# A change to a kernel

A Trainium2 kernel in raw Bass. Each change is traced through the code before it is run; then its result is given, and at the end why.

## The inputs

From the reference program:

~~~python
D_MODEL = 1024
BATCH = 1
SEQ = 256
DEPTH = 1
NSA_HEADS = 8
NSA_KV_HEADS = 2
NSA_GROUP = NSA_HEADS // NSA_KV_HEADS
NSA_HEAD_DIM = 128
CMP_BLOCK = 32
CMP_STRIDE = 16
CMP_HIDDEN = 256
SEL_BLOCK = 64
SEL_TOPK = 16
WINDOW = 512
NSA_Q_BLOCK = 64
MLA_HEADS = 8
MLA_Q_RANK = 384
MLA_KV_RANK = 256
MLA_NOPE_DIM = 128
MLA_ROPE_DIM = 64
MLA_QK_DIM = MLA_NOPE_DIM + MLA_ROPE_DIM
MLA_V_DIM = 128
MLA_Q_BLOCK = 128
D_FF = 2816
CONV_WIDTH = 3
ROPE_THETA = 10000.0
NORM_EPS = 1e-6
NEG_INF = -1e30
SEL_FORCE = 1e9
W_NSA_Q = NSA_HEADS * NSA_HEAD_DIM
W_NSA_KV = NSA_KV_HEADS * NSA_HEAD_DIM
IN_SPLITS = (W_NSA_Q,
             W_NSA_KV, W_NSA_KV,
             W_NSA_KV, W_NSA_KV,
             W_NSA_KV, W_NSA_KV,
             3 * NSA_HEADS,
             MLA_Q_RANK, MLA_KV_RANK,
             MLA_ROPE_DIM,
             2 * D_MODEL)
IN_WIDTH = sum(IN_SPLITS)
IN_OFFSETS = tuple(int(v) for v in np.cumsum(IN_SPLITS)[:-1])
DEPTH_2 = 2
N_ODD = DEPTH_2 // 2
def setup_inputs(seed=0):
    out = dict(first_inputs(seed))
    for name, value in second_inputs(seed + 1).items():
        if name != "x":
            out[name + "_2"] = value
    return out
def setup_inputs(seed=0):
    import zlib
    import numpy as np
    out = dict(_drawn_inputs(seed))
    spreads = {}
    factors = {'attn_norm': 7.677,
     'nsa_q_norm': 8.0,
     'nsa_kc_norm': 8.0,
     'nsa_ks_norm': 8.0,
     'nsa_kw_norm': 8.0,
     'cmp_k_pe': 3.802,
     'mla_cq_norm': 8.0,
     'mla_ckv_norm': 8.0,
     'mla_q_norm': 8.0,
     'mla_k_norm': 8.0,
     'b_conv': 39.477,
     'b_pw1_2': 52.765,
     'ln_b_2': 121.58,
     'b_pw2_2': 71.248,
     'ffn_norm': 8.0,
     'cmp_v_pe': 2.955,
     'norm_mix_pre_2': 11.499,
     'norm_mix_post_2': 27.969,
     'norm_ffn_pre_2': 13.598,
     'norm_ffn_post_2': 27.461,
     'b_dw_2': 34.159,
     'ln_g_2': 40.904,
     'b_forget_2': 8.0}
    for name, (base, spread) in spreads.items():
        noise = np.random.default_rng([zlib.crc32(name.encode()), seed]).standard_normal(out[name].shape)
        drawn = base * np.exp(spread * noise) if base else spread * noise
        out[name] = __import__('jax').numpy.asarray(drawn.astype(out[name].dtype))
    for name, factor in factors.items():
        out[name] = (out[name] * factor).astype(out[name].dtype)
    return out
~~~

## The kernel

This version passes the check below. Parts that the changes do not touch are left out, as marked.

~~~python
import numpy as np
import concourse.bass as bass
from concourse import mybir
F32 = mybir.dt.float32
F32R = mybir.dt.float32r
ACT = mybir.ActivationFunctionType
ALU = mybir.AluOpType
AX = mybir.AxisListType.X
D, S = 1024, 256
NF = 22
NEG = -1e30
EPS = 1e-6
def _param_table():
    names = [("attn_norm", 8), ("ffn_norm", 8), ("b_ada", 48), ("c", 8), ("nsa_q_norm", 1), ("nsa_kc_norm", 1),
             ("nsa_ks_norm", 1), ("nsa_kw_norm", 1), ("q_sw", 1), ("ks_sw", 1), ("kw_sw", 1),
# ... lines 16 to 22 stand in the diff
        out[n] = (at, k)
        at += k
    return out, at
PT_, NPAR = _param_table()
CT_ = {}
NCON = 0
for _n, _k in [("ident", 128), ("ones_lo", 128), ("ones_hi", 128), ("perm64", 128), ("perm32", 128),
               ("cos", 256), ("sin", 256), ("cosr", 256), ("sinr", 256), ("mask2", 256), ("tri", 256),
# ... lines 31 to 36 stand in the diff
    "uq": [(3, 512)] * 3, "ukv": [(2, 1024)] * 2, "wo": [(8, 256)] * 4,
    "up": [(8, 256)] * 22, "down": [(8, 256), (8, 256), (6, 256)] * 4,
    "win2": [(8, 256)] * 12, "wf2": [(8, 8)], "wout2": [(8, 256)] * 4,
    "f0": [(8, 256)] * 22, "g0": [(8, 256), (8, 256), (6, 256)] * 4,
    "pw1": [(8, 256)] * 8, "pw2": [(8, 256)] * 4,
# ... lines 42 to 85 left out
    def hit(self, *key):
        self.n += self.step
        assert self.value.setdefault(key, self.n) == self.n, key
        return self.sem
class Count:
    def _op(self, *a, **k):
# ... lines 92 to 98 stand in the diff
    def take(self, reader):
        self.i = (self.i + 1) % len(self.bufs)
        old, self.free[self.i] = self.free[self.i], reader
        return self.bufs[self.i], old
# ... lines 103 to 108 left out
def build(nc, ins, out):
    place = [-(-nc.sbuf_base // 64) * 64]
    def sb(name, shape, dt=F32):
        n = 4
        for k in shape[1:]:
            n *= k
        at, place[0] = place[0], place[0] + -(-n // 32) * 32
        return nc.alloc_sbuf_tensor_at(name, shape, dt, offset=at)
    def pair(name, nch):
        return sb(name + "_h", [128, nch, 256], F32R), sb(name + "_l", [128, nch, 256], F32R)
    par, con = sb("par_sb", [128, NPAR]), sb("con_sb", [128, NCON])
    X = sb("X", [128, 8, 256])
    ones, epst = sb("ones", [128, 128]), sb("epst", [128, 8])
# ... lines 122 to 124 left out
    H = pair("H", 8)
    sqt = [sb(f"sq{i}", [128, 512]) for i in range(2)]
    rst = [sb(f"rst{i}", [128, 512]) for i in range(2)]
    tm = [sb(f"tm{i}", [128, 512]) for i in range(4)]
# ... lines 129 to 136 left out
    place[0] = phase
# ... lines 138 to 147 left out
    place[0] = late
# ... lines 149 to 153 left out
    place[0] = attn
# ... lines 155 to 159 left out
    place[0] = attn
# ... lines 161 to 163 left out
            [sb(f"soft{i}", [128, 8]) for i in range(3)])
    ptc = [rst[1][:, 0:256], rst[1][:, 256:512]]
    place[0] = phase
    Mt = sb("Mt", [128, 8, 256])
# ... lines 168 to 173 stand in the diff
    fv = sb("fv", [128, 2, 8, 128])
    lf, lt1, lt2 = sb("lf", [128, 2, 8]), sb("lt1", [128, 2, 8]), sb("lt2", [128, 2, 8])
    ctok = sb("ctok", [128, 2, 8])
    nlb = [sb(f"nlb{i}", [128, 2, 128]) for i in range(2)]
    soft_f = ([sb(f"P{i}", [128, 384])[:] for i in range(3)], [sb(f"PT{i}", [128, 384])[:] for i in range(2)],
              [sb(f"smf{i}", [128, 8]) for i in range(3)])
# ... lines 180 to 191 stand in the diff
    def sig(name, step=1):
        s = Sig(nc.alloc_semaphore(name), step)
        sigs.append(s)
        return s
    par_in, x_in, con_in, cw2_in = (sig(n, 16) for n in ("par_in", "x_in", "con_in", "cw2_in"))
    raw_in = [sig(f"raw_in{r}", 16) for r in range(NR)]
    stored = sig("stored", 16)
    w_hi, w_lo, unit = sig("w_hi"), sig("w_lo"), sig("unit")
    const_set, c_exp, c_silu = sig("const_set"), sig("c_exp"), sig("c_silu")
    ada_sum, ada_row, ada_col, mod_set = sig("ada_sum"), sig("ada_row"), sig("ada_col"), sig("mod_set")
    sq_set, stat, rs_ln, rs = sig("sq_set"), sig("stat"), sig("rs_ln"), sig("rs")
    n_mul, n_hi, n_lo = sig("n_mul"), sig("n_hi"), sig("n_lo")
    zeroed, tab_set = sig("zeroed"), sig("tab_set")
# ... lines 205 to 211 left out
    m_sq, m_stat, m_nope, m_rope = sig("m_sq"), sig("m_stat"), sig("m_nope"), sig("m_rope")
    gt_exp, gt_set = sig("gt_exp"), sig("gt_set")
    cmp_sc, cmp_max, cmp_p, cmp_w = sig("cmp_sc"), sig("cmp_max"), sig("cmp_p"), sig("cmp_w")
    score, smax, sneg, sexp, snorm = sig("score"), sig("smax"), sig("sneg"), sig("sexp"), sig("snorm")
    turned, t_copy, pv, o_set = sig("turned"), sig("t_copy"), sig("pv"), sig("o_set")
    x_dve, x_pool, mt_mul = sig("x_dve"), sig("x_pool"), sig("mt_mul")
    u_id, u_conv, u_silu, u_mul, u_rn = sig("u_id"), sig("u_conv"), sig("u_silu"), sig("u_mul"), sig("u_rn")
# ... lines 219 to 227 stand in the diff
    def cc(name, a=0, b=None):
        o, k = CT_[name]
        return con[:, o + a:o + (k if b is None else b)]
    def v2(t):
        return t.rearrange("p (k t) -> p k t", t=256)
    def bc2(t, n=2):
        return t.unsqueeze(1).to_broadcast([128, n, 256])
# ... lines 235 to 245 left out
    def parts(key):
        _, nk, w = off[key]
        return nk, w, ((0, (nk + 1) // 2 * w), ((nk + 1) // 2 * w, nk * w))
    def split_hi(act, key):
        j = SAT[key]
        for half, (a, b) in enumerate(parts(key)[2]):
# ... lines 252 to 255 left out
            act.activation(whi[j % NS][:, a:b], raw_of(key)[:, a:b], ACT.Copy).then_inc(w_hi.hit(key, half), 1)
    def split_lo(dve, key):
        j = SAT[key]
        for half, (a, b) in enumerate(parts(key)[2]):
            dve.wait_ge(*w_hi(key, half))
            dve.tensor_tensor(wlo[j % NS][:, a:b], raw_of(key)[:, a:b], whi[j % NS][:, a:b].bitcast(F32),
                              ALU.subtract).then_inc(w_lo.hit(key, half), 1)
# ... lines 263 to 271 left out
    G, M = Ring(banks[0:3]), Ring(banks[3:7])
    where = Places(banks[0])
    bank7 = [()]
    def mm_fm(pe, key, act, ready, bank, col, k0=0, start=True, stop=True, by_k=False, done=None, k_range=None,
              m_range=(0, 1)):
        nk, w, _ = parts(key)
# ... lines 278 to 283 left out
        for n, (m, kt) in enumerate(steps):
# ... lines 285 to 290 left out
            for i, (a, b) in enumerate(PR):
                ins_ = pe.matmul(bank[:, m * 256:(m + 1) * 256], wt[a][:, kt * w + col + m * 128:kt * w + col + m * 128 + 128],
                                 act[b][:, k0 + kt, :], start=kt == 0 and i == 0 and start and (m == 0 or not fold),
                                 stop=kt == nk - 1 and i == 2 and stop, skip_group_check=fold)
            if n == len(steps) - 1 and done:
                ins_.then_inc(done, 1)
    def mm_tm(pe, key, act, ready, bank, col, width, done):
        nk, w, _ = parts(key)
        j = SAT[key]
        wt = (whi[j % NS], wlo[j % NS])
        for t in range(2):
            for kt in range(nk):
# ... lines 303 to 306 left out
                for i, (a, b) in enumerate(PR):
                    ins_ = pe.matmul(bank[:, t * width:(t + 1) * width], act[b][:, kt, t * 128:(t + 1) * 128],
                                     wt[a][:, kt * w + col:kt * w + col + width], start=kt == 0 and i == 0,
                                     stop=kt == nk - 1 and i == 2)
        ins_.then_inc(done, 1)
# ... lines 312 to 315 left out
    sq_ring, zt_ring, rst_ring, tm_ring = Ring(sqt), Ring(zts), Ring(rst), Ring(tm)
    def square(act, src, st, p, ready, n=512, bias=None):
        buf, old = sq_ring.take(stat(st, p))
        if old:
            act.wait_ge(*old)
        if ready:
            act.wait_ge(*ready)
        where["sq", st, p] = buf
        act.activation(buf[:, 0:n], src, ACT.Square).then_inc(sq_set.hit(st, p), 1)
    def stat_pe(pe, st, p, src, n, first, last, ready, reader=None):
        pe.wait_ge(*ready)
        if first and bank7[0]:
            pe.wait_ge(*bank7[0])
        for j in range(n):
            ins_ = pe.matmul(banks[7][:, 0:256], ones[:], src[:, j * 256:(j + 1) * 256], start=first and j == 0,
                             stop=last and j == n - 1)
        ins_.then_inc(stat.hit(st, p), 1)
        if last:
            bank7[0] = reader or rs_ln(st)
    def rstd(act, st, ready, dim, src, to, n=256, eps=0, free=()):
        act.wait_ge(*ready)
        if free:
            act.wait_ge(*free)
        act.activation(to[:, 0:n], src, ACT.Ln, bias=epst[:, eps:eps + 1], scale=1.0 / dim).then_inc(rs_ln.hit(st), 1)
        act.wait_ge(*rs_ln(st))
        act.activation(to[:, 0:n], to[:, 0:n], ACT.Exp, scale=-0.5).then_inc(rs.hit(st), 1)
    def temp(dve, key, reader):
        buf, old = tm_ring.take(reader)
        if old:
            dve.wait_ge(*old)
        where[key] = buf
        return buf
# ... lines 348 to 351 left out
    def norm_hi(act, gen, k, to, add=None, used=()):
# ... lines 353 to 360 left out
    def norm_lo(dve, gen, k, to, add=None):
        dve.wait_ge(*n_hi(gen, k))
        x = where["tm", gen, k]
        if add is None:
            dve.tensor_tensor(to[1][:, k, :], x[:, 0:256], to[0][:, k, :].bitcast(F32),
                              ALU.subtract).then_inc(n_lo.hit(gen, k), 1)
        else:
            dve.scalar_tensor_tensor(out=to[1][:, k, :], in0=x[:, 0:256], scalar=add,
                                     in1=to[0][:, k, :].bitcast(F32), op0=ALU.add,
                                     op1=ALU.subtract).then_inc(n_lo.hit(gen, k), 1)
    def ada_mm_pe(pe, u):
        b, old = G.take(ada_row(u))
# ... lines 373 to 379 left out
        for kt in range(8):
            ins_ = pe.matmul(b[0:1, 0:256], cs[:, kt:kt + 1], r[:, kt * 256:kt * 256 + 256], start=kt == 0, stop=kt == 7)
        ins_.then_inc(unit.hit("ada", u), 1)
    def ada_row_act(act, u):
# ... lines 384 to 386 left out
        act.activation(rows[u % 4][0:1, :], where["ada", u][0:1, 0:256], ACT.Copy).then_inc(ada_row.hit(u), 1)
# ... lines 388 to 390 left out
        b, old = G.take(mod_set(u))
# ... lines 392 to 413 left out
    def ada_sums_pe(pe, u):
        b, old = G.take(mod_set(u))
# ... lines 416 to 420 left out
        for m in range(2):
            for j in range(2):
                ins_ = pe.matmul(b[:, m:m + 1], x[:, j * 256 + m * 128:j * 256 + m * 128 + 128], ones[:, 0:1], start=j == 0,
                                 stop=j == 1)
        ins_.then_inc(ada_col.hit(u), 1)
# ... lines 426 to 439 left out
        b, old = G.take(z_copy("kc"))
# ... lines 441 to 451 left out
    def head_act(act):
        act.preload_act_table_set("natural_log_exp_and_others")
        act.wait_ge(*par_in())
        act.activation(ce[:], pc("c", 0, 8), ACT.Exp, scale=-1.0).then_inc(c_exp.hit(), 1)
# ... lines 456 to 469 left out
    def tail_dve(dve, j):
# ... lines 471 to 473 left out
        dve.scalar_tensor_tensor(out=gmod[:, 2 * j:2 * j + 2], in0=mod[:, 8 + 2 * j:10 + 2 * j], scalar=1.0,
                                 in1=pc("attn_norm", 2 * j, 2), op0=ALU.add, op1=ALU.mult).then_inc(n_mul.hit("g", j), 1)
        if j == 0:
            dve.wait_ge(*rs("x0"))
        dve.wait_ge(*n_mul("g", j))
        for k in (2 * j, 2 * j + 1):
            norm_mul(dve, "A", k, X, gmod[:, k:k + 1], rst[0])
        for k in (2 * j, 2 * j + 1):
            norm_lo(dve, "A", k, H, add=mod[:, k:k + 1])
# ... lines 483 to 488 stand in the diff
        dve.tensor_scalar(ce[:], ce[:], 1.0, None, ALU.add).then_inc(c_silu.hit(0), 1)
        dve.wait_ge(*c_silu(0))
        dve.reciprocal(ce[:], ce[:]).then_inc(c_silu.hit(1), 1)
        dve.wait_ge(*c_silu(1))
        dve.tensor_tensor(cs[:], pc("c", 0, 8), ce[:], ALU.mult).then_inc(c_silu.hit(2), 1)
# ... lines 494 to 506 left out
    def head_copy_act(act, name, key):
        b = where[key]
        buf, old = zt_ring.take(rope_set(name))
# ... lines 510 to 513 left out
        act.activation(buf[:], b[:], ACT.Copy).then_inc(z_copy.hit(name), 1)
# ... lines 515 to 520 left out
    def head_pe2(pe, name):
        pm, old = M.take(rope_b(name))
# ... lines 523 to 526 left out
        pe.matmul(pm[:], cc("perm64"), where["z", name][:], start=True, stop=True).then_inc(perm_done.hit(name), 1)
# ... lines 528 to 535 left out
        buf, old = rst_ring.take(rope_set(name))
        where["r", name] = buf
        rstd(act, name, ones_done(name), 128, where["sm", name][:], buf, n=512, free=old)
    def rope_dve(dve, name, z, zs, C, S_, dst, n, r=None):
        a, b = (v2(temp(dve, ("rope", i, name), rope_set(name))[:])[:, 0:n, :] for i in range(2))
        dve.tensor_tensor(a, z, bc2(C, n), ALU.mult).then_inc(rope_a.hit(name), 1)
        dve.wait_ge(*perm_done(name))
        dve.tensor_tensor(b, zs, bc2(S_, n), ALU.mult).then_inc(rope_b.hit(name), 1)
# ... lines 544 to 546 left out
        else:
            dve.tensor_tensor(a, a, b, ALU.add).then_inc(rope_ab.hit(name), 1)
            dve.wait_ge(*rope_ab(name))
            dve.wait_ge(*rs(name))
            dve.tensor_tensor(dst, a, r, ALU.mult).then_inc(rope_set.hit(name), 1)
    def head_dve2(dve, name):
        dve.wait_ge(*z_copy(name))
        if name == "kc":
            dve.wait_ge(*con_in())
            C, S_ = cc("cos"), cc("sin")
        else:
            t = tabs["q" if name[0] == "q" else name]
            dve.wait_ge(*tab_set("q" if name[0] == "q" else name))
            C, S_ = t[0][:], t[1][:]
        rope_dve(dve, name, v2(where["z", name][:]), v2(where["pm", name][:]), C, S_, DST[name], 2,
                 None if name == "kc" else v2(where["r", name][:]))
    def cmp_pe(pe, nm, ui):
# ... lines 564 to 567 left out
        key = (nm + "1", ui)
        pe.wait_ge(*raw_ready(key))
        for j in range(8):
            jj = ui * 8 + j
            ins_ = pe.matmul(banks[7][0:30, 0:256], xb[kv][:, jj, :], raw_of(key)[:, j * 256:j * 256 + 256], start=jj == 0,
                             stop=jj == 31)
        ins_.then_inc(unit.hit(*key), 1)
        if ui == 3:
            bank7[0] = cmp_row(kv)
    def cmp_row_act(act, kv):
        act.wait_ge(*unit(("ck1", "cv1")[kv], 3))
        act.activation(hrow[kv][:], banks[7][0:30, 0:256], ACT.Copy).then_inc(cmp_row.hit(kv), 1)
    def hidden_pe(pe, kv):
        b, old = M.take(cmp_hid(kv, 2))
# ... lines 582 to 586 left out
        pe.transpose(b[:, 32:62], hrow[kv][:, 128:256], cc("ident")[0:30, 0:30]).then_inc(cmp_turn.hit(kv), 1)
    def hid_z(kv):
        return where["hid", kv][:, 0:64].rearrange("p (m n) -> p m n", n=32)[:, :, 0:30]
    def hidden_act(act, kv):
        act.wait_ge(*cmp_turn(kv))
        act.activation(hid[2 * kv + 1][:], hid_z(kv), ACT.Exp, scale=-1.0).then_inc(cmp_exp.hit(kv), 1)
# ... lines 593 to 601 left out
        b, old = G.take(cmp_set("k"))
# ... lines 603 to 610 left out
        buf, old = sq_ring.take(ones_done("kcmp"))
# ... lines 612 to 617 left out
        sm, old = M.take(rs_ln("kcmp"))
# ... lines 619 to 624 left out
        buf, old = rst_ring.take(cmp_set("k"))
# ... lines 626 to 629 left out
        dve.scalar_tensor_tensor(out=kcn[:], in0=where["key"][:, 0:30], scalar=pc("nsa_kc_norm"),
                                 in1=where["r", "kcmp"][:, 0:30], op0=ALU.mult, op1=ALU.mult).then_inc(cmp_set.hit("k"), 1)
    def value_pe(pe):
        b, old = G.take(cmp_set("v"))
# ... lines 634 to 637 left out
        for g in range(2):
            for m in range(2):
                ins_ = pe.matmul(b[0:15, g * 128:(g + 1) * 128], hid[2][:, m, g * 15:(g + 1) * 15],
# ... lines 641 to 647 left out
    def gemm_pe(pe, key, act, ready, reader, by_k=False):
        b, old = G.take(reader)
        if old:
            pe.wait_ge(*old)
        where[key] = b
        mm_fm(pe, key, act, ready, b, 0, by_k=by_k, done=unit.hit(*key))
# ... lines 654 to 708 left out
    def windows_pool(pool, kv, pe_):
        for g in range(2):
            for jj in range(2):
# ... lines 712 to 714 left out
                ins_ = pool.tensor_tensor(dst, src, pb, ALU.add)
# ... lines 716 to 732 left out
        for n, key, k0, m in (("vs", ("win", 8), 0, 3), ("vw", ("win", 9), 3, 2)):
# ... lines 734 to 740 left out
        b, old = G.take(gt_exp())
# ... lines 742 to 745 left out
        pm, old = M.take(rope_b("kr"))
# ... lines 747 to 758 left out
        for half in range(4):
# ... lines 760 to 773 left out
        for half in range(4):
# ... lines 775 to 781 left out
    def mla_stat_pe(pe, n, p, rsq, ones2):
        sm, old = M.take(rs_ln(n, p))
# ... lines 784 to 787 left out
        sq = where["msq", n, p]
        for j in range(2):
            pe.matmul(sm[:, j * 256:j * 256 + 256], ones[:], sq[:, j * 256:j * 256 + 256], start=True, stop=False)
            ins_ = pe.matmul(sm[:, j * 256:j * 256 + 256], cc(ones2[j]), rsq, start=False, stop=True)
        ins_.then_inc(m_stat.hit(n, p), 1)
    def mla_sq_act(act, n, p, nope):
        buf, old = sq_ring.take(m_stat(n, p))
# ... lines 795 to 799 left out
        buf, old = rst_ring.take(m_rope(n, p))
        where["r", n, p] = buf
        key = (n, p)
# ... lines 803 to 808 left out
    def latent_act(act):
# ... lines 810 to 813 left out
        for n, key, dst, lat, k0, m in (("vs", ("win", 8), vs, cqn, 0, 3), ("vw", ("win", 9), vw, ckvn, 3, 2)):
# ... lines 815 to 826 left out
        act.activation(gtmp[:], where["wg", 0][:, 0:48].rearrange("p (t g) -> p t g", g=24), ACT.Exp,
                       scale=-1.0).then_inc(gt_exp.hit(), 1)
# ... lines 829 to 837 left out
        for half in range(4):
# ... lines 839 to 851 left out
        for half in range(4):
# ... lines 853 to 862 left out
        for n, key, lat, k0, m, gn in (("vs", ("win", 8), cqn, 0, 3, "mla_cq_norm"),
                                       ("vw", ("win", 9), ckvn, 3, 2, "mla_ckv_norm")):
# ... lines 865 to 885 left out
        for half in range(4):
# ... lines 887 to 890 left out
        for half in range(4):
# ... lines 892 to 897 left out
        key = ("mq", p)
# ... lines 899 to 932 left out
        def __init__(self, name, lhs, rhs, vals, scale, gate=None, mask=None, start=True, stop=True, cmp=None, done=None):
# ... lines 934 to 1114 left out
        free = list(M.free)
# ... lines 1116 to 1187 left out
        dve.tensor_scalar(mod[:, 16:24], mod[:, 16:24], 0.5, None, ALU.mult).then_inc(mod_set.hit("half"), 1)
# ... lines 1189 to 1193 left out
        b, old = G.take(reader)
        if old:
            pe.wait_ge(*old)
        where[name, c] = b
# ... lines 1198 to 1228 left out
        buf, old = rst_ring.take(n_mul(gen, 7))
# ... lines 1230 to 1244 left out
    def up_act(act):
        act.wait_ge(*mod_set(19))
        norm8_act(act, "F", "wo", adds=lambda k: mod[:, 24 + k:25 + k], used=unit("wo", 3))
        for c in range(NF):
# ... lines 1249 to 1255 left out
            for m in range(2):
                act.activation(w[:, m, :], z[:, m, :], ACT.Identity, bias=pc("b_conv", 2 * c + m),
                               scale=pc("w_conv", (2 * c + m) * 3 + 2)).then_inc(u_id.hit(c, m), 1)
# ... lines 1259 to 1276 left out
        dve.tensor_tensor(gl[1][:, c, :], where["tm", n, c][:, 0:256], gl[0][:, c, :].bitcast(F32), ALU.subtract).then_inc(
            g_lo.hit(n, c), 1)
# ... lines 1279 to 1339 left out
    def project_act(act, name, nk3=False, bias=None, free=()):
        act.preload_act_table_set("natural_log_exp_and_others")
        for c in range(4):
            last = (name, 3 * c + 2) if nk3 else (name, c)
# ... lines 1344 to 1375 left out
        buf, old = rst_ring.take(mt_mul(name, 7))
# ... lines 1377 to 1446 left out
        key = ("win2", i)
# ... lines 1448 to 1455 left out
    def fox_act(act, i):
        key = ("win2", i)
# ... lines 1458 to 1468 left out
        else:
            if i == 8:
                act.wait_ge(*zeroed("fk"))
            for m in range(2):
                for e in range(2):
                    rw = slice(64 * e, 64 * e + 64)
                    ins_ = act.activation(fk[rw, 2 * (k + m) + e, :], b[rw, m * 256:(m + 1) * 256], ACT.Copy)
            ins_.then_inc(ev_act.hit("fk", i - 8), 1)
    def fox_dve(dve, i):
        key = ("win2", i)
# ... lines 1479 to 1486 left out
        else:
# ... lines 1488 to 1490 left out
            for e in range(2):
                src = z.rearrange("p t (a e d) -> p t a e d", e=2, d=64)[:, :, :, e, :]
                dst = fv[:, :, h0:h0 + 4, :].rearrange("p t (a e) d -> p t a e d", e=2)[:, :, :, e, 64 * e:64 * e + 64]
                for t in range(2):
                    ins_ = dve.tensor_copy(dst[:, t], src[:, t])
# ... lines 1496 to 1499 left out
        dve.tensor_scalar(x, gct[:, kk, :], pc("short", kk * 3 + 2), None, ALU.mult).then_inc(f_conv.hit(kk, 0), 1)
        for s in (1, 2):
            dve.wait_ge(*f_conv(kk, s - 1))
            dve.scalar_tensor_tensor(out=x[:, s:256], in0=gct[:, kk, 0:256 - s], scalar=pc("short", kk * 3 + 2 - s),
                                     in1=x[:, s:256], op0=ALU.mult, op1=ALU.add).then_inc(f_conv.hit(kk, s), 1)
# ... lines 1505 to 1522 left out
    def mask_pe(pe, h):
        if not 0 <= h < 8:
            return
        b, old = G.take(f_mask(h))
# ... lines 1527 to 1532 left out
        pe.matmul(b[:, 128:256], n2[:, 1, :], cc("tri", 0, 128), start=False, stop=True, skip_group_check=True).then_inc(
            f_cum.hit(h), 1)
    def mix0_pe(pe):
        for i in range(6, 12):
            fox_pe(pe, i)
        b, old = G.take(f_lf(0))
# ... lines 1539 to 1543 left out
        b, old = M.take(f_one("ct"))
# ... lines 1545 to 1550 left out
        pe.matmul(b[:, 8:16], cc("tri", 0, 128), lf[:, 1, :], start=False, stop=True).then_inc(f_cum.hit("ct"), 1)
# ... lines 1552 to 1556 left out
        free = list(M.free)
# ... lines 1558 to 1560 left out
    def mix0_act(act):
# ... lines 1562 to 1568 left out
        act.activation(lt2[:], lt2[:], ACT.Exp, scale=-1.0).then_inc(f_one.hit("exp"), 1)
        act.wait_ge(*f_lf(1))
        act.activation(lt2[:], lt2[:], ACT.Ln).then_inc(f_one.hit("ln"), 1)
        fox_act(act, 0)
        act.wait_ge(*f_cum("ct"))
        act.activation(ctok[:], where["ct"][:, 0:16].rearrange("p (t h) -> p t h", t=2), ACT.Copy).then_inc(f_one.hit("ct"), 1)
        def done(j):
# ... lines 1576 to 1580 left out
            act.activation(buf[:, 0:256], OB[:, 0:256], ACT.Copy).then_inc(ev_act.hit("fox", p), 1)
            where["yx", p] = buf
            act.wait_ge(*ev_act("fox", p))
            act.activation(yc[0][:, 4 + p, :], buf[:, 0:256], ACT.Copy).then_inc(n_hi.hit("Y", 4 + p), 1)
# ... lines 1585 to 1591 left out
    def mix0_dve(dve):
# ... lines 1593 to 1602 left out
        dve.wait_ge(*f_one("ln"))
        dve.scalar_tensor_tensor(out=lf[:], in0=lt1[:], scalar=0.0, in1=lt2[:], op0=ALU.min, op1=ALU.subtract).then_inc(
# ... lines 1605 to 1610 left out
        def done(j):
            p = j.done[1]
            dve.wait_ge(*n_hi("Y", 4 + p))
            dve.tensor_tensor(yc[1][:, 4 + p, :], where["yx", p][:, 0:256], yc[0][:, 4 + p, :].bitcast(F32),
                              ALU.subtract).then_inc(n_lo.hit("Y", 4 + p), 1)
# ... lines 1616 to 1619 left out
                short_dve(dve, SHORT_AT.index(n))
        jobs_dve(dve, FOX, soft_f, fill, lambda h: mask_dve(dve, h), done)
        project_dve(dve, "wout2")
    def mix0_pool(pool):
# ... lines 1624 to 1657 stand in the diff
            if old:
                act.wait_ge(*old)
# ... lines 1660 to 1749 stand in the diff
        latent_pe(pe)
        attn_pe(pe)
        wo_pe(pe)
# ... lines 1753 to 1780 left out
        buf, old = rst_ring.take(mt_mul("g1", 7))
# ... lines 1782 to 1815 left out
    def sp_program(sp):
        sp.dma_start(par[:], ins["par"]).then_inc(par_in.hit(), 16)
        for i, key in enumerate(ORDER):
            if i == 2:
                sp.dma_start(X[:].rearrange("p k t -> p (k t)"), ins["x"]).then_inc(x_in.hit(), 16)
            if i == 12:
                sp.dma_start(con[:], ins["con"]).then_inc(con_in.hit(), 16)
            if i == 14:
# ... lines 1824 to 1829 stand in the diff
            src = ins[key[0]][o:o + 128 * nk * w].rearrange("(p f) -> p f", p=128)
            sp.dma_start(raw[i % NR][:, 0:nk * w], src).then_inc(raw_in[i % NR].hit(i // NR), 16)
        for k in range(8):
            sp.wait_ge(*x_new("g1", k, None))
            sp.dma_start(out[:, k * 256:(k + 1) * 256], X[:, k, :]).then_inc(stored.hit(k), 16)
        sp.wait_ge(*stored(7))
# ... lines 1836 to 1856 left out
def _consts():
    f = np.float32
    c = np.zeros((128, NCON), f)
    def put(n, a):
        o, k = CT_[n]
        c[:, o:o + k] = a
    p = np.arange(128)
    put("ident", np.eye(128))
    put("ones_lo", (p < 64).astype(f)[:, None] * np.ones((1, 128), f))
    put("ones_hi", (p >= 64).astype(f)[:, None] * np.ones((1, 128), f))
    for n, h in (("perm64", 64), ("perm32", 32)):
        m = np.zeros((128, 128), f)
        m[p ^ h, p] = 1.0
        put(n, m)
    pos = np.arange(S, dtype=f)
    for cn, sn, dim in (("cos", "sin", 128), ("cosr", "sinr", 64)):
        half = dim // 2
        inv = (f(10000.0) ** (-np.arange(half, dtype=f) * f(2.0) / f(dim))).astype(f)
        ang = (pos[:, None] * inv[None, :]).astype(f)
        co, si = np.cos(ang).T, np.sin(ang).T
        idx = p % half
        sign = np.where(p % dim < half, -1.0, 1.0).astype(f)[:, None]
        put(cn, co[idx])
        put(sn, si[idx] * sign)
    q = p[:, None]
    k = p[None, :]
    put("mask2", np.concatenate([np.zeros((128, 128)), np.where(k <= q, 0.0, NEG)], 1))
    put("tri", np.concatenate([(q <= k).astype(f), np.ones((128, 128))], 1))
    n = np.arange(15)
    ok = np.stack([(16 * n[None, :] + 31) <= (p[:, None] + 128 * t) for t in range(2)], 1).reshape(128, 30)
# ... lines 1887 to 1892 stand in the diff
    r = range
    par = np.zeros((128, NPAR), np.float32)
    def put(n, a):
        o, k = PT_[n]
        par[:, o:o + k] = a
# ... lines 1898 to 1905 left out
    for a, s in (("mq", "mla_q_norm"), ("mk", "mla_k_norm")):
# ... lines 1907 to 1910 left out
        put(a + "_rsw", np.concatenate([sw, sw])[:, None])
    pair = [x for c in r(22) for x in (c, 22 + c)]
    put("w_conv", i["w_conv"][0].reshape(3, 44, 128)[:, pair].transpose(2, 1, 0).reshape(128, 132))
    put("b_conv", i["b_conv"][0].reshape(44, 128)[pair].T)
    for n, s in (("mix_pre", "norm_mix_pre_2"), ("mix_post", "norm_mix_post_2"), ("ffn_pre", "norm_ffn_pre_2"),
                 ("ffn_post", "norm_ffn_post_2")):
        put(n, _cols(i[s]))
# ... lines 1918 to 1928 stand in the diff
    def blocks(a, n, w=256):
        return [np.arange(a + w * j, a + w * (j + 1)) for j in r(n)]
    o = _OFFS
    win = i["w_in"][0]
    cq = np.concatenate([np.arange(o[8], o[11]), np.arange(o[10], o[11])])
    cols = (blocks(o[1], 1) + blocks(o[2], 1) + blocks(o[0], 4) + blocks(o[3], 1) + blocks(o[5], 1) + blocks(o[4], 1)
# ... lines 1935 to 1962 left out
def kernel(**inputs):
# ... lines 1964 to 1967 left out
    ins = {n: nc.dram_tensor(n, a.shape, F32, kind="ExternalInput").ap() for n, a in arrays.items()}
# ... lines 1969 to 1973 left out
~~~

## The check

Each version is built for the chip and then run in the instruction-level simulator with its race detector on. The run must end, and the outputs must be finite and agree with the reference within bounds. A version can fail by a data race, a semaphore race, a deadlock, NaN or inf, wrong values, a read of memory that it has not written, or a refusal by the build. The simulator fills memory that was never written with NaN and refuses most reads of bytes that still belong to an earlier tile.

## Change 1, to the kernel above

~~~diff
--- before.py
+++ after.py
@@ -16,7 +16,7 @@
              ("cmp_k_pe", 32), ("cmp_v_pe", 32), ("mla_cq_norm", 3), ("mla_ckv_norm", 2),
              ("mq_nope", 1), ("mk_nope", 1), ("mq_rope", 1), ("mk_rope", 1), ("mq_rsw", 1), ("mk_rsw", 1),
              ("w_conv", 132), ("b_conv", 44), ("mix_pre", 16), ("mix_post", 16), ("ffn_pre", 16), ("ffn_post", 16),
-             ("short", 12), ("b_pw1", 16), ("w_dw", 248), ("b_dw", 8), ("ln_g", 8), ("ln_b", 8), ("b_pw2", 8),
+             ("short", 12), ("b_pw1", 16), ("ln_g", 8), ("ln_b", 8), ("b_pw2", 8),
              ("b_forget", 8)]
     at, out = 0, {}
     for n, k in names:
@@ -31,6 +31,7 @@
                ("cadd", 30), ("cmul", 30)]:
     CT_[_n] = (NCON, _k)
     NCON += _k
+NDFT = 1920
 UNITS = {
     "win": [(8, 256)] * 21, "wg": [(8, 24)], "ada": [(8, 256)] * 24,
     "ck1": [(8, 256)] * 4, "ck2": [(2, 128)], "cv1": [(8, 256)] * 4, "cv2": [(2, 128)],
@@ -92,7 +93,7 @@
         return self
     preload_act_table_set = matmul = transpose = activation = mul = tensor_tensor = tensor_scalar = scalar_tensor_tensor = _op
     tensor_copy = tensor_reduce = tensor_tensor_reduce = reciprocal = memset = dma_start = _op
-    wait_ge = then_inc = _op
+    bn_stats = bn_aggr = wait_ge = then_inc = _op
 class Ring:
     def __init__(self, bufs):
         self.bufs, self.i, self.free = bufs, -1, [()] * len(bufs)
@@ -168,6 +169,7 @@
     block2 = place[0]
     gl = pair("gl", NF)
     uw = [sb(f"uw{i}", [128, 2, 256]) for i in range(3)]
+    ffn_end = place[0]
     place[0] = block2
     gbt, gct = sb("gbt", [128, 4, 256]), sb("gct", [128, 4, 256])
     fq, fk = sb("fq", [128, 4, 256]), sb("fk", [128, 8, 256])
@@ -180,12 +182,16 @@
     mh = [sb(f"mh{i}", [128, 384]) for i in range(3)]
     yc = pair("yc", 8)
     place[0] = block2
-    U = sb("U", [128, 8, 286])
-    Cv = sb("Cv", [128, 8, 256])
-    mu = sb("mu", [128, 256])
-    NPE, NACT = 10, 7
-    pt = [[sb(f"pt{i}_{k}", [128, 256]) for k in range(NACT)] for i in range(2)]
-    dg = [[sb(f"dg{i}_{k}", [128, 128]) for k in range(NPE)] for i in range(2)]
+    Wr, Wi, Wn, Wc = (sb(n, [128, 1024]) for n in ("Wr", "Wi", "Wn", "Wc"))
+    Yc = sb("Yc", [128, 1024])
+    Cv = sb("Cv", [128, 2, 1024])
+    ut = [sb(f"ut{i}", [128, 2, 256]) for i in range(2)]
+    Ya = [sb(f"Ya{i}", [128, 2, 256]) for i in range(2)]
+    Yb = sb("Yb", [128, 2, 256])
+    bst, lnp = sb("bst", [128, 2, 4, 6]), sb("lnp", [128, 2, 4])
+    place[0] = max(place[0], ffn_end)
+    dft = sb("dft", [128, NDFT])
+    wdw = sb("wdw", [31, 1024])
     banks = [nc.alloc_psum_tensor(f"ps{i}", [128, 512], F32) for i in range(8)]
     SB, TB, OB = banks[3:5], banks[5:7], banks[7]
     sigs = []
@@ -219,9 +225,11 @@
     g_hi, g_lo = sig("g_hi"), sig("g_lo")
     f_gate, f_conv, f_mask = sig("f_gate"), sig("f_conv"), sig("f_mask")
     f_neg, f_cum, f_lf, f_one = sig("f_neg"), sig("f_cum"), sig("f_lf"), sig("f_one")
-    glu, dg_set, tap_act, tap_pool, tap_pe, tap_dve = (sig(n) for n in ("glu", "dg_set", "tap_act", "tap_pool", "tap_pe",
-                                                                       "tap_dve"))
-    conv_sum, conv_set, ln_mu, ln_c, ln_silu = sig("conv_sum"), sig("conv_set"), sig("ln_mu"), sig("ln_c"), sig("ln_silu")
+    glu, u_turn, u_copy, dft_w, dft_ws, dft_u = (sig(n) for n in ("glu", "u_turn", "u_copy", "dft_w", "dft_ws", "dft_u"))
+    dft_p, dft_y, dft_done, cv_set, bn_set = (sig(n) for n in ("dft_p", "dft_y", "dft_done", "cv_set", "bn_set"))
+    ln_var, ln_rstd, ln_x0, ln_x1, ln_hi, ln_turn, ln_silu = (
+        sig(n) for n in ("ln_var", "ln_rstd", "ln_x0", "ln_x1", "ln_hi", "ln_turn", "ln_silu"))
+    dft_in, bdw_in = sig("dft_in", 16), sig("bdw_in", 16)
     def pc(name, i=0, n=1):
         a = PT_[name][0]
         return par[:, a + i:a + i + n]
@@ -483,6 +491,7 @@
     def head_dve(dve):
         dve.memset(ones[:], 1.0).then_inc(const_set.hit("ones"), 1)
         dve.memset(epst[:, 0:1], EPS).then_inc(const_set.hit("eps0"), 1)
+        dve.memset(epst[:, 2:4], -0.5)
         dve.memset(epst[:, 1:2], 1e-5).then_inc(const_set.hit("eps1"), 1)
         dve.wait_ge(*par_in())
         dve.wait_ge(*c_exp())
@@ -1624,34 +1633,135 @@
         pool.wait_ge(*n_mul("mix0", 0))
         pool.memset(fk[:], 0.0).then_inc(zeroed.hit("fk"), 1)
         pool.memset(fv[:], 0.0).then_inc(zeroed.hit("fv"), 1)
-    K0 = NPE + NACT
-    def taps_pe(pe, c):
-        b, old = M.take(conv_set(c))
-        if old:
-            pe.wait_ge(*old)
-        where["tap", c] = b
-        pe.wait_ge(*dg_set(c))
+    FD = dft[:, 0:768].rearrange("p (t m) -> p t m", t=2)
+    FW = dft[0:31, 768:1152]
+    GI = dft[:, 1152:1920].rearrange("p (m t) -> p m t", m=3)
+    def taps_pe(pe, m, half):
+        b, old = M.take(dft_ws(m, half))
+        if old:
+            pe.wait_ge(*old)
+        where["taps", m, half] = b
+        pe.matmul(b[:], FW[:, m * 128:(m + 1) * 128], wdw[:, half * 512:(half + 1) * 512], start=True, stop=True).then_inc(
+            dft_w.hit(m, half), 1)
+    def taps_act(act, m, half):
+        b, cols = where["taps", m, half], slice(half * 512, half * 512 + 512)
+        act.wait_ge(*dft_w(m, half))
+        if m == 1:
+            act.mul(Wn[:, cols], b[:], -1.0)
+        act.activation((Wr, Wi, Wc)[m][:, cols], b[:], ACT.Copy).then_inc(dft_ws.hit(m, half), 1)
+    def glu_turn_pe(pe, c):
+        if c % 2 == 0:
+            b, old = M.take(u_copy(c // 2))
+            if old:
+                pe.wait_ge(*old)
+            where["ut", c // 2] = b
+        b, x = where["ut", c // 2], where["tm", "glu", c]
         pe.wait_ge(*glu(c))
-        for k in range(NPE):
-            ins_ = pe.matmul(b[:, 0:256], dg[c % 2][k][:], U[:, c, k:k + 256], start=k == 0, stop=k == NPE - 1)
-        ins_.then_inc(tap_pe.hit(c), 1)
+        for t in range(2):
+            ins_ = pe.transpose(b[:, t * 256 + c % 2 * 128:t * 256 + c % 2 * 128 + 128], x[:, t * 128:(t + 1) * 128], cc("ident"))
+        ins_.then_inc(u_turn.hit(c), 1)
+    def turned_act(act, p):
+        act.wait_ge(*u_turn(2 * p + 1))
+        if p >= 2:
+            act.wait_ge(*dft_u(p - 2))
+        act.activation(ut[p % 2][:], v2(where["ut", p][:]), ACT.Copy).then_inc(u_copy.hit(p), 1)
+    def forward_pe(pe, p):
+        a, old = M.take(dft_p(p, "c"))
+        if old:
+            pe.wait_ge(*old)
+        c, old = M.take(dft_p(p, "c"))
+        if old:
+            pe.wait_ge(*old)
+        where["A", p], where["C", p] = a, c
+        pe.wait_ge(*u_copy(p))
+        for m in range(3):
+            o = (a[:, 0:256], a[:, 256:512], c[:, 0:256])[m]
+            for t in range(2):
+                ins_ = pe.matmul(o, FD[:, t, m * 128:(m + 1) * 128], ut[p % 2][:, t, :], start=t == 0, stop=t == 1)
+        ins_.then_inc(dft_u.hit(p), 1)
+    def product_dve(dve, p):
+        a, y, cols = v2(where["A", p][:]), Ya[p % 2], slice(p * 256, p * 256 + 256)
+        dve.wait_ge(*dft_u(p))
+        if p == 0:
+            dve.wait_ge(*dft_ws(2, 1))
+        if p >= 2:
+            dve.wait_ge(*dft_done(p - 2))
+        if p >= 1:
+            dve.wait_ge(*dft_y(p - 1))
+        dve.tensor_tensor(Yb[:, 0, :], a[:, 1, :], Wn[:, cols], ALU.mult)
+        dve.tensor_tensor(Yb[:, 1, :], a[:, 0, :], Wi[:, cols], ALU.mult)
+        dve.tensor_tensor(y[:], a, bc2(Wr[:, cols]), ALU.mult).then_inc(dft_p.hit(p, "a"), 1)
+        if p == 0:
+            dve.wait_ge(*bdw_in())
+        dve.tensor_tensor(Yc[0:58, cols], where["C", p][0:58, 0:256], Wc[0:58, cols], ALU.mult).then_inc(dft_p.hit(p, "c"), 1)
+        dve.wait_ge(*dft_p(p, "a"))
+        dve.tensor_tensor(y[:], y[:], Yb[:], ALU.add).then_inc(dft_y.hit(p), 1)
+    def inverse_pe(pe, p):
+        b, old = M.take(cv_set(p))
+        if old:
+            pe.wait_ge(*old)
+        where["cv", p] = b
+        pe.wait_ge(*dft_y(p))
+        ys = (Ya[p % 2][:, 0, :], Ya[p % 2][:, 1, :], Yc[:, p * 256:p * 256 + 256])
+        for t in range(2):
+            for m in range(3):
+                ins_ = pe.matmul(b[:, t * 256:(t + 1) * 256], GI[:, m, t * 128:(t + 1) * 128], ys[m], start=m == 0, stop=m == 2)
+        ins_.then_inc(dft_done.hit(p), 1)
+    def conv_act(act, p):
+        act.wait_ge(*dft_done(p))
+        act.activation(Cv[:, :, p * 256:(p + 1) * 256], v2(where["cv", p][:]), ACT.Copy).then_inc(cv_set.hit(p), 1)
+    def stats_dve(dve, p):
+        dve.wait_ge(*cv_set(p))
+        for t in range(2):
+            ins_ = dve.bn_stats(bst[:, t, p, :], Cv[:, t, p * 256:(p + 1) * 256])
+        ins_.then_inc(bn_set.hit(p), 1)
+    def ln_turn_pe(pe, p):
+        b, old = M.take(ln_silu(2 * p + 1))
+        if old:
+            pe.wait_ge(*old)
+        where["lnT", p] = b
+        pe.wait_ge(*ln_x0(p // 2))
+        pe.wait_ge(*ln_x1(p // 2))
+        for m in range(2):
+            for t in range(2):
+                ins_ = pe.transpose(b[:, m * 256 + t * 128:m * 256 + t * 128 + 128],
+                                    Cv[:, t, p * 256 + m * 128:p * 256 + m * 128 + 128], cc("ident"))
+        ins_.then_inc(ln_turn.hit(p), 1)
     def mix1_pe(pe):
+        pe.wait_ge(*dft_in(1))
+        for m, half in ((0, 0), (0, 1), (1, 0), (1, 1)):
+            taps_pe(pe, m, half)
         for c in range(8):
             gemm_pe(pe, ("pw1", c), H, normed("mix1") if c == 0 else held, glu(c), by_k=c == 0)
-            if c:
-                taps_pe(pe, c - 1)
-            if c > 1:
-                stat_pe(pe, "mu", c - 2, Cv[:, c - 2, :], 1, c == 2, False, conv_set(c - 2))
-        taps_pe(pe, 7)
-        for c in (6, 7):
-            stat_pe(pe, "mu", c, Cv[:, c, :], 1, False, c == 7, conv_set(c), reader=ln_mu())
+            if c == 0:
+                taps_pe(pe, 2, 0)
+                taps_pe(pe, 2, 1)
+            else:
+                glu_turn_pe(pe, c - 1)
+            if c in (3, 5, 7):
+                forward_pe(pe, (c - 3) // 2)
+            if c in (4, 6):
+                inverse_pe(pe, (c - 4) // 2)
+        glu_turn_pe(pe, 7)
+        inverse_pe(pe, 2)
+        forward_pe(pe, 3)
+        inverse_pe(pe, 3)
         for p in range(4):
-            stat_pe(pe, "lnv", p, where["sq", "lnv", p], 2, p == 0, p == 3, sq_set("lnv", p))
+            ln_turn_pe(pe, p)
         project_pe(pe, "pw2", H, normed("ln"))
     def mix1_act(act):
         norm8_act(act, "mix1", "mix1", used=unit("f0", 21))
+        for m, half in ((0, 0), (0, 1), (1, 0), (1, 1)):
+            taps_act(act, m, half)
         for c in range(8):
             next_hi(act, ("pw1", c))
+            if c == 1:
+                taps_act(act, 2, 0)
+                taps_act(act, 2, 1)
+            if c in (3, 5, 7):
+                turned_act(act, (c - 3) // 2)
+            if c in (5, 7):
+                conv_act(act, (c - 5) // 2)
             buf, old = zt_ring.take(glu(c))
             b = where["pw1", c]
             act.wait_ge(*unit("pw1", c))
@@ -1660,90 +1770,72 @@
             where["sig", c] = buf
             act.activation(buf[:, 0:256], b[:, 256:512], ACT.Sigmoid, bias=pc("b_pw1", 2 * c + 1)).then_inc(
                 ev_act.hit("sig", c), 1)
-            if c > 1:
-                act.wait_ge(*tap_pe(c - 2))
-            for k in range(NPE):
-                ins_ = act.activation(dg[c % 2][k][:], cc("ident"), ACT.Copy, scale=pc("w_dw", c * 31 + k))
-            ins_.then_inc(dg_set.hit(c), 1)
-            act.wait_ge(*glu(c))
-            if c > 1:
-                act.wait_ge(*conv_sum(c - 2))
-            for k in range(NACT):
-                act.activation(pt[c % 2][k][:], U[:, c, NPE + k:NPE + k + 256], ACT.Copy,
-                               scale=pc("w_dw", c * 31 + NPE + k)).then_inc(tap_act.hit(c, k), 1)
-        act.preload_act_table_set("natural_log_exp_and_others")
-        act.wait_ge(*stat("mu", 7))
-        act.mul(mu[:], banks[7][:, 0:256], 1.0 / D).then_inc(ln_mu.hit(), 1)
-        for p in range(4):
-            square(act, Cv[:, 2 * p:2 * p + 2, :], "lnv", p, ln_c(2 * p + 1))
-        buf, old = rst_ring.take(n_mul("ln", 7))
-        where["r", "ln"] = buf
-        rstd(act, "lnv", stat("lnv", 3), D, banks[7][:, 0:256], buf, eps=1, free=old)
+        turned_act(act, 3)
+        act.activation(lnp[:, :, 3], epst[:, 0:2], ACT.Silu)
+        conv_act(act, 2)
+        conv_act(act, 3)
+        act.wait_ge(*ln_var("t1"))
+        for half in range(2):
+            x = Cv[:, 1, half * 512:(half + 1) * 512]
+            act.activation(x, x, ACT.Identity, bias=lnp[:, 1, 1:2], scale=lnp[:, 1, 0:1]).then_inc(ln_x1.hit(half), 1)
         for k in range(8):
             x = where["tm", "ln", k][:, 0:256]
-            act.wait_ge(*n_mul("ln", k))
-            act.activation(x, x, ACT.Silu, bias=pc("ln_b", k)).then_inc(ln_silu.hit(k), 1)
-            act.wait_ge(*ln_silu(k))
+            act.wait_ge(*ln_turn(k // 2))
+            if k >= 4:
+                act.wait_ge(*n_lo("ln", k - 4))
+            act.activation(x, where["lnT", k // 2][:, k % 2 * 256:k % 2 * 256 + 256], ACT.Silu, bias=pc("ln_b", k),
+                           scale=pc("ln_g", k)).then_inc(ln_silu.hit(k), 1)
             if k == 0:
                 act.wait_ge(*unit("pw1", 7))
-            act.activation(H[0][:, k, :], x, ACT.Copy).then_inc(n_hi.hit("ln", k), 1)
+            if k % 2:
+                act.wait_ge(*ln_silu(k))
+                act.activation(H[0][:, k, :], x, ACT.Copy).then_inc(n_hi.hit("ln", k), 1)
         project_act(act, "pw2", bias=lambda k: pc("b_pw2", k), free=(x_dve("g0", 6), x_pool("g0", 7)))
     def mix1_dve(dve):
         norm8_dve(dve, "mix1", "mix1", lambda k: pc("mix_pre", 8 + k))
-        def end(c):
-            cv = Cv[:, c, :]
-            dve.wait_ge(*tap_dve(c, "sum"))
-            dve.wait_ge(*tap_pool(c, NACT - 1))
-            dve.tensor_tensor(cv, cv, pt[c % 2][0][:], ALU.add).then_inc(conv_sum.hit(c), 1)
-            dve.wait_ge(*conv_sum(c))
-            dve.wait_ge(*tap_pe(c))
-            dve.tensor_tensor(cv, cv, where["tap", c][:, 0:256], ALU.add).then_inc(conv_set.hit(c), 1)
         for c in range(8):
             next_lo(dve, ("pw1", c))
-            if c == 0:
-                dve.wait_ge(*zeroed("U"))
+            if c in (4, 6):
+                product_dve(dve, (c - 4) // 2)
+            if c in (5, 7):
+                stats_dve(dve, (c - 5) // 2)
+            x = temp(dve, ("tm", "glu", c), u_turn(c))
             dve.wait_ge(*ev_act("sig", c))
-            dve.scalar_tensor_tensor(out=U[:, c, 30:286], in0=where["pw1", c][:, 0:256], scalar=pc("b_pw1", 2 * c),
+            dve.scalar_tensor_tensor(out=x[:, 0:256], in0=where["pw1", c][:, 0:256], scalar=pc("b_pw1", 2 * c),
                                      in1=where["sig", c][:, 0:256], op0=ALU.add, op1=ALU.mult).then_inc(glu.hit(c), 1)
-            cv, y = Cv[:, c, :], temp(dve, ("tm", "conv", c), tap_dve(c, "sum"))[:, 0:256]
-            dve.wait_ge(*glu(c))
-            dve.tensor_scalar(cv, U[:, c, K0:K0 + 256], pc("w_dw", c * 31 + K0), pc("b_dw", c), ALU.mult, ALU.add).then_inc(
-                tap_dve.hit(c, K0), 1)
-            dve.tensor_scalar(y, U[:, c, K0 + 1:K0 + 257], pc("w_dw", c * 31 + K0 + 1), None, ALU.mult).then_inc(
-                tap_dve.hit(c, K0 + 1), 1)
-            for k in range(K0 + 2, 31):
-                o = cv if (k - K0) % 2 == 0 else y
-                dve.wait_ge(*tap_dve(c, k - 2))
-                dve.scalar_tensor_tensor(out=o, in0=U[:, c, k:k + 256], scalar=pc("w_dw", c * 31 + k), in1=o, op0=ALU.mult,
-                                         op1=ALU.add).then_inc(tap_dve.hit(c, k), 1)
-            dve.wait_ge(*tap_dve(c, 30))
-            dve.tensor_tensor(cv, cv, y, ALU.add).then_inc(tap_dve.hit(c, "sum"), 1)
-            if c:
-                end(c - 1)
-        end(7)
-        dve.wait_ge(*ln_mu())
+        product_dve(dve, 2)
+        stats_dve(dve, 2)
+        product_dve(dve, 3)
+        stats_dve(dve, 3)
+        dve.wait_ge(*bn_set(3))
+        for t in range(2):
+            ins_ = dve.bn_aggr(lnp[:, t, 1:3], bst[:, t, :, :])
+        ins_.then_inc(ln_var.hit("aggr"), 1)
+        dve.wait_ge(*ln_var("aggr"))
+        dve.tensor_scalar(lnp[:, :, 2], lnp[:, :, 2], 1e-5, None, ALU.add).then_inc(ln_var.hit("eps"), 1)
+        dve.wait_ge(*ln_rstd())
+        dve.scalar_tensor_tensor(out=lnp[:, :, 1], in0=lnp[:, :, 1], scalar=-1.0, in1=lnp[:, :, 0], op0=ALU.mult,
+                                 op1=ALU.mult).then_inc(ln_var.hit("t1"), 1)
+        dve.wait_ge(*ln_var("t1"))
+        for half in range(2):
+            x = Cv[:, 0, half * 512:(half + 1) * 512]
+            dve.tensor_scalar(x, x, lnp[:, 0, 0:1], lnp[:, 0, 1:2], ALU.mult, ALU.add).then_inc(ln_x0.hit(half), 1)
         for k in range(8):
-            dve.tensor_tensor(Cv[:, k, :], Cv[:, k, :], mu[:], ALU.subtract).then_inc(ln_c.hit(k), 1)
-        dve.wait_ge(*rs("lnv"))
-        for k in range(8):
-            dve.wait_ge(*ln_c(k))
             x = temp(dve, ("tm", "ln", k), n_lo("ln", k))
-            dve.scalar_tensor_tensor(out=x[:, 0:256], in0=Cv[:, k, :], scalar=pc("ln_g", k),
-                                     in1=where["r", "ln"][:, 0:256], op0=ALU.mult, op1=ALU.mult).then_inc(n_mul.hit("ln", k), 1)
-            if k:
-                norm_lo(dve, "ln", k - 1, H)
-        norm_lo(dve, "ln", 7, H)
+            dve.wait_ge(*ln_silu(k))
+            if k % 2:
+                norm_lo(dve, "ln", k, H)
+            else:
+                dve.tensor_copy(H[0][:, k, :], x[:, 0:256]).then_inc(ln_hi.hit(k), 1)
+                dve.wait_ge(*ln_hi(k))
+                dve.tensor_tensor(H[1][:, k, :], x[:, 0:256], H[0][:, k, :].bitcast(F32), ALU.subtract).then_inc(
+                    n_lo.hit("ln", k), 1)
         project_dve(dve, "pw2")
     def mix1_pool(pool):
         pool.wait_ge(*unit("g0", 11))
-        pool.memset(U[:], 0.0).then_inc(zeroed.hit("U"), 1)
-        for c in range(8):
-            acc = pt[c % 2][0][:]
-            for k in range(1, NACT):
-                pool.wait_ge(*tap_act(c, k))
-                if k > 1:
-                    pool.wait_ge(*tap_pool(c, k - 1))
-                pool.tensor_tensor(acc, acc, pt[c % 2][k][:], ALU.add).then_inc(tap_pool.hit(c, k), 1)
+        pool.memset(Yc[:], 0.0).then_inc(zeroed.hit("Yc"), 1)
+        pool.wait_ge(*ln_var("eps"))
+        pool.tensor_tensor(lnp[:, :, 0], lnp[:, :, 2], epst[:, 2:4], ALU.pow).then_inc(ln_rstd.hit(), 1)
     def pe_program(pe):
         head_pe(pe)
         proj_pe(pe)
@@ -1824,6 +1916,13 @@
                 sp.wait_ge(*n_lo("A", 7))
                 for k, n in enumerate(("ck2", "cv2")):
                     sp.dma_start(cw2[k][:], ins[n].rearrange("(p f) -> p f", p=128)).then_inc(cw2_in.hit(k), 16)
+            if key == ("f0", 3):
+                sp.wait_ge(*unit("wout2", 3))
+                sp.dma_start(dft[:], ins["dft"]).then_inc(dft_in.hit(0), 16)
+                sp.dma_start(wdw[:], ins["wdw"]).then_inc(dft_in.hit(1), 16)
+            if key == ("pw1", 6):
+                sp.wait_ge(*zeroed("Yc"))
+                sp.dma_start(Yc[58:59, :], ins["bdw"]).then_inc(bdw_in.hit(), 16)
             o, nk, w = off[key]
             if i >= NR:
                 sp.wait_ge(*freed(ORDER[i - NR]))
@@ -1887,6 +1986,33 @@
     put("cadd", np.where(ok, 0.0, NEG))
     put("cmul", ok)
     return c
+def _transforms():
+    n, t, k = 286, np.arange(256), np.arange(31)
+    f, e = np.arange(1, 129), np.arange(129, 143)
+    w = 2 * np.pi / n
+    def re(f, x):
+        return np.cos(w * (np.outer(x, f) % n))
+    def im(f, x):
+        return -np.sin(w * (np.outer(x, f) % n))
+    def last(x, kinds):
+        out = np.zeros((len(x), 128))
+        for j, kind in enumerate(kinds):
+            out[:, 14 * j:14 * j + 14] = kind(e, x)
+        out[:, 56:58] = re(np.array([0, 143]), x)
+        return out
+    out = np.zeros((128, NDFT))
+    fwd = np.concatenate([re(f, t), im(f, t), last(t, (re, im, re, im))], 1)
+    out[:, 0:768] = fwd.reshape(2, 128, 384).transpose(1, 0, 2).reshape(128, 768)
+    lag = 30 - k
+    out[0:31, 768:1152] = np.concatenate([re(f, lag), im(f, lag), last(lag, (re, im, im, re))], 1)
+    inv = np.zeros((128, 3, 256))
+    inv[:, 0], inv[:, 1] = 2 / n * re(f, t).T, 2 / n * im(f, t).T
+    for j, g in enumerate((re(e, t), -re(e, t), im(e, t), im(e, t))):
+        inv[14 * j:14 * j + 14, 2] = 2 / n * g.T
+    inv[56:58, 2] = re(np.array([0, 143]), t).T / n
+    inv[58, 2] = 1.0
+    out[:, 1152:1920] = inv.reshape(128, 768)
+    return out.astype(np.float32)
 _OFFS = np.cumsum([0, 1024, 256, 256, 256, 256, 256, 256, 24, 384, 256, 64, 2048])
 def _layout(inp):
     i = {k: np.asarray(v) for k, v in inp.items()}
@@ -1918,11 +2044,11 @@
     put("short", i["w_short_conv_2"][0].reshape(3, 4, 128).transpose(2, 1, 0).reshape(128, 12))
     pair8 = [x for c in r(8) for x in (c, 8 + c)]
     put("b_pw1", i["b_pw1_2"][0].reshape(16, 128)[pair8].T)
-    put("w_dw", i["w_dw_2"][0].reshape(31, 8, 128).transpose(2, 1, 0).reshape(128, 248))
-    for n, s in (("b_dw", "b_dw_2"), ("ln_g", "ln_g_2"), ("ln_b", "ln_b_2"), ("b_pw2", "b_pw2_2")):
+    for n, s in (("ln_g", "ln_g_2"), ("ln_b", "ln_b_2"), ("b_pw2", "b_pw2_2")):
         put(n, _cols(i[s][0]))
     put("b_forget", np.broadcast_to(i["b_forget_2"][0][None, :], (128, 8)))
-    out = {"par": par, "con": _consts(),
+    out = {"par": par, "con": _consts(), "dft": _transforms(), "wdw": np.ascontiguousarray(i["w_dw_2"][0]),
+           "bdw": i["b_dw_2"],
            "x": np.ascontiguousarray(i["x"][0].T.reshape(8, 128, 256).transpose(1, 0, 2).reshape(128, 2048))}
     k8 = [(0, 8)]
     k22 = [(0, 8), (8, 16), (16, 22)]
~~~

### Trace

1. Hunks in order.
 - Params: `w_dw` (248) and `b_dw` (8) leave `par`, which shrinks by 1024 B per partition.
 - `NDFT`; the dry-run class gains `bn_stats` and `bn_aggr`.
 - SBUF: `U, mu, pt, dg` go. `Wr, Wi, Wn, Wc, Yc, Cv, ut, Ya, Yb, bst, lnp` sit at `block2`; `dft, wdw` sit past `ffn_end`.
 - Semaphores are swapped; `epst[:, 2:4]` gets -0.5.
 - The mix1 PE, ACT, DVE and Pool programs become a 286-point DFT convolution plus a token-major layer norm.
 - SP loads `dft`, `wdw`, `bdw`; the host adds `_transforms`.

2. Space and aliasing, offsets from `block2`. `gl` is 2*22*1024 = 45056 B and `uw` 6144, so `ffn_end` is 51200. New tiles: four W tiles 16384, `Yc` to 20480, `Cv` to 28672, `ut` to 32768, `Ya` to 36864, `Yb` to 38912, `bst` and `lnp` to 39136. All lie under `gl`. `dft` is 51200–58880, `wdw` 58880–62976.
 The mix0 set is 20480+8192+256+2048+4608+3072+96+4608 = 43360, then `yc` to 59744. So of the mix0 set `dft` overlays only `yc`. The end of the `block2` layouts moves up 3232 B less 1024; the whole total cannot be formed from the printed lines.

3. Can the `dft` load hit `yc` in use? SP runs `sp.wait_ge(*unit("wout2", 3))` first, and `wout2` is the last PE reader of `yc`. f0 and g0 use only bytes below 51200. Two DMAs share `dft_in`, but PE waits `dft_in(1)` = 32, the full total of both, so a partial count cannot satisfy it.

4. Can W or `Yc` writes hit live `gl`? ACT writes W after `dft_w`, an increment of a PE matmul issued after g0's matmuls; the Trainium skill's tensor engine page states that matmuls start and complete in program order. Pool's memset of `Yc` waits `unit("g0", 11)`. Both ordered.

5. M ring, four banks (slots 0–3). Counted from the slot that the first tap takes: taps (0,0),(0,1),(1,0),(1,1) take 0–3; taps (2,*) take 0,1 after `dft_ws(0,*)`. c=1: ut0 in slot 2. c=3: ut1 in 3, A0 in 0, C0 in 1. c=4: inverse 0 in 2, after `u_copy(0)`. c=5: ut2 in 3, A1 in 0, C1 in 1, after `dft_p(0,"c")`, which follows all DVE reads of both. c=6: inverse 1 in 2 after `cv_set(0)`. c=7: ut3 in 3, A2 in 0, C2 in 1. Tail: inverse 2 in 2, A3 in 3, C3 in 0, inverse 3 in 1, `ln_turn` in 2, 3, 0, 1. Every take names the last reader of the prior use. Odd-c transposes reuse the bank before ACT reads, since ACT waits `u_turn(2 * p + 1)`.

6. Does the interleaving deadlock? PE c=3 `forward_pe(0)` needs `u_copy(0)`; ACT c=3 supplies it from `u_turn(1)`, set at PE c=2. DVE c=4 `product_dve(0)` needs `dft_u(0)` (PE c=3). PE c=4 `inverse_pe(0)` needs `dft_y(0)` (DVE c=4); its gemm precedes that. ACT c=5 `conv_act(0)` needs `dft_done(0)`; DVE c=5 stats need `cv_set(0)`. PE c=6 needs `cv_set(0)` and `dft_y(1)` (DVE c=6). Tail: `glu_turn_pe(7)` needs `glu(7)`; DVE then does product 2; PE inverse 2; ACT `turned_act(3)` then `conv_act(2)`; DVE stats 2, product 3 after forward 3. No cycle.

7. `bdw_in`: SP issues it before the `pw1` 6 weight load, after `zeroed("Yc")`. SP has by then issued only `pw1` 5 and earlier. Pool reaches the memset once g0 is complete, and g0 needs only earlier loads. DVE waits for it at p=0, so row 58 is present before `inverse_pe`, which waits `dft_y(0)`. Partition rows 59–127 stay zero from the memset. DVE writes rows 0–57 only. Nothing unwritten reaches the matmul.

8. Reuse: `Yb` is rewritten only after `dft_y(p - 1)`; `Ya` after `dft_done(p - 2)`; `ut` after `dft_u(p - 2)`. The uncounted DVE multiplies into `Yb` come before the multiply that raises `dft_p(p,"a")`, which the add waits for; the vector engine queue is strict FIFO.

9. Arithmetic. Bins 1..128 fill m=0,1; 129..142 (14 bins) and 0, 143 fill m=2. Yb0 = Im*(-Wi), Yb1 = Re*Wi, y += Wr*(Re, Im): the complex product. The third block: kinds (re,im,re,im) times (re,im,im,re), inverse (re,-re,im,im), correct with `im` = -sin. Period 286 = 256+30, lag 30-k matches `U[:, c, k:k+256]` with 30 leading zeros. The bias row has weight 1. The host reshape of `fwd` matches `FD`. Channel columns are natural order, as `w_dw` was viewed before.

10. Layer norm. `bn_aggr` puts mean, variance in slots 1, 2; eps added; Pool raises to -0.5 into slot 0. `epst[:, 2:4]` has no own increment, but later DVE increments follow it in FIFO order and Pool waits `ln_var("eps")`. `t1` sets -mean*rstd. DVE scales token half 0, ACT half 1, both after `t1`; `ln_turn_pe` waits `ln_x0` and `ln_x1`. ACT's dummy write goes to slot 3 only. Whether Pool's `pow` has a builder rule the Trainium skill does not say.

11. `tm` slots now written by ACT: ln k=0..3 reuse glu 4..7, whose reader is `u_turn`; ACT has passed `ln_turn(0)`, later on PE. k>=4 waits `n_lo("ln", k - 4)`. H: for k=0 DVE writes `H[0]` after only `ln_silu(0)`, which ACT raises before its `unit("pw1", 7)` wait. Is that early? `ln_silu(0)` follows `ln_turn(0)`, which PE raises after the pw1 7 matmuls, so H has been read.

12. `n_hi("ln", k)` is now hit for odd k only. `norm_lo` is called for odd k only. What `normed` waits on is left out; a wait on an even `n_hi` would be a missing key, while `n_lo` covers both. No printed line decides against it. Removed waits (`zeroed("U")`, taps, `ln_mu`) guarded accesses that are gone.

13. No fault follows from the printed lines. The riskiest access is DVE's write of `H[0][:, 0, :]`, closed by `act.wait_ge(*ln_turn(k // 2))`. The remaining doubt is the unseen `normed`, the host shape of `w_dw_2` and operand rules for `pow` and `bn_aggr`. The forecast is a pass.

Verdict before the run: it passes the check (chance of passing: 83 in 100).

### Result

The version passed the check. It also gave the right result on a Trainium2 chip.

## Why change 1 passed

A near version failed with a semaphore race:

~~~text
SemaphoreRace: PE (I-7661) waits for semaphore $197 ln_x >= 1, which can be met by DVE (I-13852) (incremented it to 1) and also by Activation (I-11256) (incremented it to 3), Activation (I-11257) (incremented it to 4): on hardware the wait may pass after either.
~~~

From that version to this one:

~~~diff
--- before.py
+++ after.py
@@ -228,5 +228,6 @@
     glu, u_turn, u_copy, dft_w, dft_ws, dft_u = (sig(n) for n in ("glu", "u_turn", "u_copy", "dft_w", "dft_ws", "dft_u"))
     dft_p, dft_y, dft_done, cv_set, bn_set = (sig(n) for n in ("dft_p", "dft_y", "dft_done", "cv_set", "bn_set"))
-    ln_var, ln_rstd, ln_x, ln_turn, ln_silu = (sig(n) for n in ("ln_var", "ln_rstd", "ln_x", "ln_turn", "ln_silu"))
+    ln_var, ln_rstd, ln_x0, ln_x1, ln_hi, ln_turn, ln_silu = (
+        sig(n) for n in ("ln_var", "ln_rstd", "ln_x0", "ln_x1", "ln_hi", "ln_turn", "ln_silu"))
     dft_in, bdw_in = sig("dft_in", 16), sig("bdw_in", 16)
     def pc(name, i=0, n=1):
@@ -1720,6 +1721,6 @@
             pe.wait_ge(*old)
         where["lnT", p] = b
-        pe.wait_ge(*ln_x(p // 2, 1))
-        pe.wait_ge(*ln_x(p // 2, 0))
+        pe.wait_ge(*ln_x0(p // 2))
+        pe.wait_ge(*ln_x1(p // 2))
         for m in range(2):
             for t in range(2):
@@ -1777,5 +1778,5 @@
         for half in range(2):
             x = Cv[:, 1, half * 512:(half + 1) * 512]
-            act.activation(x, x, ACT.Identity, bias=lnp[:, 1, 1:2], scale=lnp[:, 1, 0:1]).then_inc(ln_x.hit(half, 1), 1)
+            act.activation(x, x, ACT.Identity, bias=lnp[:, 1, 1:2], scale=lnp[:, 1, 0:1]).then_inc(ln_x1.hit(half), 1)
         for k in range(8):
             x = where["tm", "ln", k][:, 0:256]
@@ -1819,11 +1820,15 @@
         for half in range(2):
             x = Cv[:, 0, half * 512:(half + 1) * 512]
-            dve.tensor_scalar(x, x, lnp[:, 0, 0:1], lnp[:, 0, 1:2], ALU.mult, ALU.add).then_inc(ln_x.hit(half, 0), 1)
+            dve.tensor_scalar(x, x, lnp[:, 0, 0:1], lnp[:, 0, 1:2], ALU.mult, ALU.add).then_inc(ln_x0.hit(half), 1)
         for k in range(8):
             x = temp(dve, ("tm", "ln", k), n_lo("ln", k))
             dve.wait_ge(*ln_silu(k))
-            if k % 2 == 0:
-                dve.tensor_copy(H[0][:, k, :], x[:, 0:256]).then_inc(n_hi.hit("ln", k), 1)
-            norm_lo(dve, "ln", k, H)
+            if k % 2:
+                norm_lo(dve, "ln", k, H)
+            else:
+                dve.tensor_copy(H[0][:, k, :], x[:, 0:256]).then_inc(ln_hi.hit(k), 1)
+                dve.wait_ge(*ln_hi(k))
+                dve.tensor_tensor(H[1][:, k, :], x[:, 0:256], H[0][:, k, :].bitcast(F32), ALU.subtract).then_inc(
+                    n_lo.hit("ln", k), 1)
         project_dve(dve, "pw2")
     def mix1_pool(pool):
~~~

The weakest point is the hand-off of the scaled `Cv` halves. DVE scales token half 0 and ACT scales token half 1, both released by `ln_var("t1")`, and nothing orders one engine against the other. PE needs both before transposing.

This version counts each engine on its own semaphore: `ln_x0.hit(half)` on DVE, `ln_x1.hit(half)` on ACT, and PE runs `pe.wait_ge(*ln_x0(p // 2))` then `pe.wait_ge(*ln_x1(p // 2))`. Each value can then be reached only by one in-order producer.

The near version put both on `ln_x`. Its message shows DVE raising it to 1 and Activation to 3 and 4, while PE waits for `>= 1`; an Activation increment could meet that wait instead. The deciding rule is that a wait must not be satisfiable by an increment that it did not count and that is ordered neither after the wait nor after the increments that it counted. The near version also waited on `ln_x(p // 2, 1)` first; the values given to its keys are not printed, so which of the two waits the message names is open. Whether its data would have been wrong on a chip was not run.

The differing lines also move the even `H[0]` increments from `n_hi` to `ln_hi`. In the near version DVE counted even k and ACT odd k on `n_hi`; the message names only `ln_x`.

The trace in hindsight. The forecast was right. Steps 5, 6 and 10 did most of the work: bank reuse, the interleaving and the `ln_x0`/`ln_x1` waits. Step 10 named the engine that scales each half and recorded that both semaphores are awaited, but did not draw from it that each semaphore has a single engine raising it, the point on which the near version failed. Step 12 noticed that `n_hi` is hit only for odd k, yet treated it as a possible missing key rather than as keeping one engine per counter. The pass settles, for this run, the doubts about `normed`, `w_dw_2` and the operands of `pow` and `bn_aggr`. Step 12 rested on the unseen `normed`; steps 8 and 10 inferred completion from the queue's FIFO order.

To carry over. When a change splits one stage between two engines, list for each semaphore which engines increment it; where an increment that a wait does not count is ordered neither after that wait nor after the increments that the wait counts, give each engine its own counter and have the consumer wait on both.
